# A change to a kernel

A Trainium2 kernel in Tile for eight cores. Each change is traced through the code before it is run; then its result is given, and at the end why.

## The inputs

From the reference program:

~~~python
D_MODEL = 2048
BATCH = 1
SEQ = 512
DEPTH = 1
D_SSD = D_MODEL // 2
D_ATT = D_MODEL // 4
D_SC = D_MODEL // 4
D_MIX = D_SSD + D_ATT + D_SC
SSD_HEAD_DIM = 64
SSD_HEADS = D_SSD // SSD_HEAD_DIM
SSD_GROUPS = 2
SSD_HEADS_PER_GROUP = SSD_HEADS // SSD_GROUPS
SSD_STATE = 128
SSD_CONV = 4
SSD_CHUNK = 128
SSD_CONV_DIM = D_SSD + 2 * SSD_GROUPS * SSD_STATE
ATT_HEAD_DIM = 64
ATT_HEADS = D_ATT // ATT_HEAD_DIM
IDX_HEADS = 8
IDX_DIM = 64
TOPK_MAX = 256
Q_BLOCK = 128
REL_BUCKETS = 32
REL_MAX_DIST = 128
SC_GROUPS = 8
SC_CONV = 3
D_FF = 5632
FFN_CONV = 3
NORM_EPS = 1e-6
IN_SIZES = (D_SSD, SSD_CONV_DIM, SSD_HEADS,
            D_ATT, D_ATT, D_ATT,
            IDX_HEADS * IDX_DIM, IDX_DIM, IDX_HEADS,
            D_SC, D_SC, D_SC)
D_IN_PROJ = (D_SSD + SSD_CONV_DIM + SSD_HEADS + 3 * D_ATT
             + IDX_HEADS * IDX_DIM + IDX_DIM + IDX_HEADS + 3 * D_SC)
kernel_name = "hybrid_ssd_dsa_shortconv_block"
~~~

The reference program's inputs, by name, type and shape, before any split over the cores:

~~~text
x: bfloat16 [1, 512, 2048]
norm_mix: bfloat16 [1, 2048]
w_in: bfloat16 [1, 2048, 6232]
ssd_conv_w: bfloat16 [1, 4, 1536]
ssd_conv_b: bfloat16 [1, 1536]
ssd_dt_bias: bfloat16 [1, 16]
ssd_a_log: bfloat16 [1, 16]
ssd_d: bfloat16 [1, 16]
ssd_norm: bfloat16 [1, 1024]
att_q_norm: bfloat16 [1, 64]
att_k_norm: bfloat16 [1, 64]
rel_bias: bfloat16 [32, 8]
sc_conv_w: bfloat16 [1, 3, 512]
w_out: bfloat16 [1, 2048, 2048]
norm_ffn: bfloat16 [1, 2048]
ffn_w_gate: bfloat16 [1, 2048, 5632]
ffn_w_up: bfloat16 [1, 2048, 5632]
ffn_conv_w: bfloat16 [1, 3, 5632]
ffn_w_down: bfloat16 [1, 5632, 2048]
~~~

## The kernel

This version passes the check below. Parts that the changes do not touch are left out, as marked.

~~~python
import contextlib
import math
import ml_dtypes
import numpy as np
import concourse.bass as bass
import concourse.tile as tile
from concourse import mybir
BF = mybir.dt.bfloat16
F32 = mybir.dt.float32
ACTF = mybir.ActivationFunctionType
ALU = mybir.AluOpType
AX = mybir.AxisListType
# ... lines 13 to 15 left out
NEG = -1e30
O_Z, O_XS, O_B, O_C, O_DT = 0, 1024, 2048, 2304, 2560
O_Q, O_K, O_V, O_QI, O_KI, O_W = 2576, 3088, 3600, 4112, 4624, 4688
O_SB, O_SC, O_SH = 4696, 5208, 5720
def input_shard_spec():
    return {
# ... lines 22 to 26 left out
        "sc_conv_w": (None, None, ALL),
# ... lines 28 to 37 left out
        np.log(np.maximum(n, 16).astype(np.float32) / np.float32(16)) / np.float32(math.log(8.0)) * np.float32(16)
    ).astype(np.int32)
    return np.where(n < 16, n, np.minimum(large, 31))
def _bf(a):
    return np.ascontiguousarray(a, dtype=np.float32).astype(ml_dtypes.bfloat16)
def _constants(nc):
    c = {}
    p = np.arange(128)
    wide = np.zeros((128, 816), np.float32)
    wide[:, 0:128] = np.eye(128)
    wide[:, 128:256] = (p[:, None] <= p[None, :])
    wide[:, 256:384] = (p[:, None] // 64 == p[None, :] // 64) / 64.0
    wide[:, 384:512] = 1.0
    wide[:96, 512:560] = (np.arange(96)[:, None] % 48 == np.arange(48)[None, :])
    wide[:, 560:688] = np.eye(128)[::-1]
    wide[:, 688:816] = np.eye(128) * NEG
    c["bfc"] = nc.inline_tensor(_bf(wide), name="c_bf")
    m2 = np.zeros((128, 129), np.float32)
    m2[:, 0:128] = (p[:, None] % 64 == p[None, :] % 64)
    m2[:, 128] = EPS
    c["m2"] = nc.inline_tensor(m2, name="c_m2")
    f = np.zeros((128, 136), np.float32)
    f[:, 0:128] = (p[:, None] <= p[None, :])
    for r in range(96):
        for h in range(8):
            f[r, 128 + h] = float(h % 2 == r // 48)
    c["f32c"] = nc.inline_tensor(f, name="c_f32")
    f = np.zeros((10, 128 * 3 + 10), np.float32)
    f[0:4, 0:128] = 1.0 / 512
    f[4:8, 128:256] = 1.0 / 512
    f[0:8, 256:384] = 1.0 / 2048
    f[:, 384:394] = np.eye(10)
    c["gm"] = nc.inline_tensor(f, name="c_gm")
    oh = np.zeros((32, 512), np.float32)
    dist = 511 - np.arange(512)
    oh[_bucket(dist), np.arange(512)] = 1.0
    c["onehot"] = nc.inline_tensor(_bf(oh), name="c_onehot")
    m = np.zeros((8, 48, 512), np.float32)
    for core in range(8):
        for b in range(3):
            for i in range(16):
                q = 128 * (b + 1) + 16 * core + i
                m[core, b * 16 + i, q + 1:] = NEG
    c["cmask"] = nc.inline_tensor(_bf(m.reshape(8 * 48, 512)), name="c_cmask")
    return c
def kernel(tc, ins, outs):
    nc = tc.nc
    con = _constants(nc)
    pid = nc.sync.partition_id()
    grp = pid // 4
    grp_pe = nc.tensor.partition_id() // 4
    V, S, G, T = nc.vector, nc.scalar, nc.gpsimd, nc.tensor
    stack = contextlib.ExitStack()
    P = stack.enter_context(tc.sbuf_pool(name="persist", bufs=1))
    psum = stack.enter_context(tc.psum_pool(name="psum", bufs=1))
    x = ins["x"][0]
    win = ins["w_in"][0].rearrange("(k p) c -> p k c", p=128)
    info = {
        False: mybir.DependencyInfo(mybir.DependencyClass.NoSync, mybir.DependencyReason.DATA),
        True: mybir.DependencyInfo(mybir.DependencyClass.Sync, mybir.DependencyReason.DATA),
    }
    def after(later, *earlier, sync=False):
        for e in earlier:
            tc.add_manual_dep(later.ins, e.ins.name, info[sync], reason="order")
        return later
    dma = nc.sync.dma_start
    bulk = []
    def load(out, in_, gate=None):
        d = dma(out=out, in_=in_)
        if len(bulk) >= 3:
            after(d, bulk[-3], sync=True)
        if gate is not None:
            after(d, gate, sync=True)
        bulk.append(d)
        return d
    bfc = P.tile([128, 816], BF, name="bfc")
    m2c = P.tile([128, 129], F32, name="m2c")
    f32c = P.tile([128, 136], F32, name="f32c")
    gmc = P.tile([10, 394], F32, name="gmc")
    sm = P.tile([128, 21], BF, name="sm")
# ... lines 118 to 124 stand in the diff
    w5 = P.tile([128, 16, 128], BF, name="w5")
    wo = P.tile([128, 16, 256], BF, name="wo")
    x1T = P.tile([128, 2, 512], BF, name="x1T")
    ident, trib, blk, ones, dup48, flip, negI = (
        bfc[:, 0:128], bfc[:, 128:256], bfc[:, 256:384], bfc[:, 384:512], bfc[0:96, 512:560],
        bfc[:, 560:688], bfc[:, 688:816])
    epsc = m2c[:, 128:129]
    trif = f32c[:, 0:128]
    stack.enter_context(tc.manual_schedule(engines={mybir.EngineType.PE, mybir.EngineType.SP}))
    phase1 = contextlib.ExitStack()
    A = phase1.enter_context(tc.sbuf_pool(name="phase1", bufs=1))
    scratch = phase1.enter_context(tc.tile_pool(name="dram", bufs=1, space=bass.MemoryType.DRAM))
    NB = {"acc": 4, "s": 2, "t": 2}
    def bank(tag, shape, dt=F32):
        return psum.tile(shape, dt, tag=tag, bufs=NB[tag], name="ps_" + tag)
    def f2k(shape, name):
        return A.tile(shape, F32, name=name, tag="f2k", bufs=5)
    pre0 = S.preload_act_table_set("natural_log_exp_and_others")
    G.memset(sm[:], 0.0)
    G.memset(sm2[:], 0.0)
    hT = A.tile([128, 2, 8, 512], BF, name="hT")
    qir = A.tile([72, 8, 48], BF, name="qir")
    bcr = A.tile([128, 4, 512], BF, name="bcr")
    mkr = A.tile([128, 3, 512], BF, name="mkr")
    ysr = A.tile([128, 8, 512], BF, name="ysr")
    ssr = A.tile([8, 512], F32, name="ssr")
    m2r = A.tile([128, 8, 512], BF, name="m2r")
# ... lines 152 to 166 stand in the diff
    sem = list(cc.sems)
    def send(n, out, in_, wait=True, acquire=None, **kw):
        cc.remote_dma_broadcast_einops(out, in_, remote_sem=sem[n], **kw)
        if wait:
            cc.wait_inc(sem[n], 16, acquire=[acquire if acquire is not None else out])
    def wload(name, cols, gate=None):
        w = A.tile([128, 16, sum(n for _, n in cols)], BF, name=name, tag="w", bufs=3)
        o = 0
        for off, n in cols:
            load(w[:, :, o:o + n], win[:, :, off if isinstance(off, slice) else bass.ds(off, n)], gate=gate)
            o += n
        return w
    wQ = wload("wQ", [(O_QI + pid * 64, 64), (slice(O_W, O_W + 8), 8), (O_DT + pid * 2, 2)])
    sq = A.tile([128, 1024], BF, name="sq", tag="e2k", bufs=4)
    sx = A.tile([128, 1], F32, name="sx")
    S.activation(sq[:], xo[:], ACTF.Square, accum_out=sx[:])
    pss = bank("s", [128, 1])
    T.matmul(pss[:], lhsT=m2c[:, 0:128], rhs=sx[:], start=True, stop=True)
    rst = A.tile([128, 1], F32, name="rst")
    S.activation(rst[:], pss[:], ACTF.Ln, bias=epsc, scale=1.0 / 2048)
    S.activation(rst[:], rst[:], ACTF.Exp, scale=-0.5)
    hh = A.tile([128, 1024], BF, name="hh", tag="e2k", bufs=4)
    hS = A.tile([128, 2, 8, 64], BF, name="hS")
    for q in range(2):
        cs = slice(512 * q, 512 * q + 512)
        V.scalar_tensor_tensor(hh[:, cs], xo[:, cs], rst[:], gB[:, cs], ALU.mult, ALU.mult)
        tph = bank("t", [128, 4, 128], BF)
        for j in range(4):
            T.transpose(tph[:, j, :], hh[:, 512 * q + 128 * j:512 * q + 128 * j + 128], ident)
        hv = hS[:, q].rearrange("p (h j) t -> p h j t", h=2)
# ... lines 197 to 203 stand in the diff
    dtb = A.tile([128, 2], BF, name="dtb")
    alog = A.tile([128, 2], BF, name="alog")
# ... lines 206 to 232 stand in the diff
    wX = wload("wX", [(O_XS + pid * 128, 128)])
    wZ = wload("wZ", [(O_Z + pid * 128, 128)])
    wS = wload("wS", [(O_SB + pid * 64, 64), (O_SC + pid * 64, 64)])
    xc = A.tile([128, 4, 256], BF, name="xc")
    load(xc[:], x[:, bass.ds(pid * 256, 256)].rearrange("(b p) c -> p b c", p=128))
    dma(out=sm2[:, 0:2], in_=ins["norm_ffn"][0].rearrange("(t p) -> p t", p=128))
    fv = ins["ffn_conv_w"][0].rearrange("t c -> c t")
    for i in range(3):
        dma(out=sm2[:, 2 + i:17 + i:3], in_=fv[0:640, i].rearrange("(j p) -> p j", p=128))
    dma(out=sm2[0:64, 17:20], in_=fv[640:704, :])
    wout = ins["w_out"][0]
    for hf in range(2):
        load(wo[:, 4 * hf:4 * hf + 4, :], wout[512 * hf:512 * hf + 512, :].rearrange("(k p) c -> p k c", p=128))
    load(wo[0:64, 8:16, :], wout[1024:1536, :].rearrange("(k p) c -> p k c", p=64))
    load(wo[64:128, 8:16, :], wout[1536:2048, :].rearrange("(k p) c -> p k c", p=64))
    gw = ins["ffn_w_gate"][0].rearrange("(k p) c -> p k c", p=128)
    uw = ins["ffn_w_up"][0].rearrange("(k p) c -> p k c", p=128)
    for hf in range(8):
        ks = slice(2 * hf, 2 * hf + 2)
        load(wg[:, ks, :], gw[:, ks, 0:640])
        load(wu[:, ks, :], uw[:, ks, 0:640])
    for hf in range(2):
# ... lines 255 to 268 stand in the diff
    accQ = proj(wQ, 74)
# ... lines 270 to 276 stand in the diff
    kix = A.tile([64, 512], BF, name="kix")
    vT = A.tile([128, 512], BF, name="vT")
    S.copy(kix[:], accA[0:64])
    V.tensor_copy(vT[64:128, :], accA[64:128])
    dps = bank("s", [128, 4, 10])
    for b in range(4):
        T.transpose(dps[:, b, :], wdt[:, 128 * b:128 * b + 128], gmc[:, 384:394])
    dt = A.tile([128, 4, 2], F32, name="dt")
    t1 = A.tile([128, 4, 2], F32, name="t1")
    acol = A.tile([128, 2], F32, name="acol")
    V.tensor_tensor(dt[:], dps[:, :, 8:10], dtb[:, None, :].to_broadcast([128, 4, 2]), ALU.add)
    V.scalar_tensor_tensor(t1[:], dt[:], -1.0, dt[:], ALU.mult, ALU.min)
# ... lines 289 to 297 stand in the diff
    T.matmul(wps[:], lhsT=w2[64:72].rearrange("p d t -> p (d t)"), rhs=ident[64:72, 64:72], start=True, stop=True)
    w8 = A.tile([96, 4, 2], F32, name="w8")
    V.tensor_tensor(w8[:].rearrange("p j e -> p (j e)"), wps[:], f32c[0:96, 128:136], ALU.mult)
    wse = A.tile([96, 4], F32, name="wse")
    V.tensor_reduce(wse[:], w8[:], AX.X, ALU.add)
    lw = A.tile([96, 4, 48], BF, name="lw")
    V.tensor_tensor(lw[:], dup48[:, None, :].to_broadcast([96, 4, 48]), wse[:, :, None].to_broadcast([96, 4, 48]), ALU.mult)
    rel = A.tile([96, 4, 512], BF, name="rel", tag="e4k")
    for j in range(4):
        rp = bank("s" if j % 2 else "t", [96, 512])
        T.matmul(rp[:], lhsT=qir[0:64, 2 * j:2 * j + 2, :].rearrange("p a t -> p (a t)"), rhs=kix[:], start=True, stop=True)
        if j % 2:
# ... lines 310 to 320 stand in the diff
    V.tensor_copy(sc[0:48, :], scp[:, 0:256])
    S.copy(sc[64:112, :], scp[:, 256:512])
    S.copy(sf[:], scp[:])
    bcs = A.tile([64, 512], BF, name="bcs")
    S.copy(bcs[:], accD[0:64])
    send(3, bcr[:], bcs[:], repeat="R (s i) f -> S (R i) s f", sizes={"s": 4, "i": 16})
    shs = A.tile([128, 512], BF, name="shs")
    S.copy(shs[64:128], accD[64:128])
    G.tensor_copy(smf[:], sm[:])
    G.tensor_copy(smf2[:], sm2[:])
    diag = A.tile([128, 15, 128], BF, name="diag")
    G.tensor_tensor(diag[:, 0:12, :], ident[:, None, :].to_broadcast([128, 12, 128]), sm[:, 0:12, None].to_broadcast([128, 12, 128]), ALU.mult)
    G.tensor_tensor(diag[:, 12:15, :], ident[:, None, :].to_broadcast([128, 3, 128]), sm[:, 18:21, None].to_broadcast([128, 3, 128]), ALU.mult)
    best = A.tile([128, 128], F32, name="best")
    for r in range(16):
        bs = best[0:112, 8 * r:8 * r + 8]
        V.max(bs, sc[0:112, :])
        if r < 15:
            V.match_replace(sc[0:112, :], bs, sc[0:112, :], -3e38)
    bB = A.tile([48, 128], F32, name="bB")
    V.tensor_copy(bB[:], best[64:112, :])
    mm_ = A.tile([48, 128], F32, name="mm_")
    V.tensor_tensor(mm_[:], best[0:48, :], bB[:, ::-1], ALU.max)
    thr = A.tile([48, 1], F32, name="thr")
    V.tensor_reduce(thr[:], mm_[:], AX.X, ALU.min)
    eq = A.tile([48, 512], BF, name="eq")
    cnt = A.tile([48, 1], F32, name="cnt")
    pre = f2k([48, 512], "pre")
    mk = A.tile([48, 512], BF, name="mk")
    V.tensor_scalar(eq[:], sf[:], thr[:], None, ALU.is_equal)
    V.tensor_scalar(mm_[:], mm_[:], thr[:], 0.0, ALU.is_equal, ALU.add, accum_out=cnt[:])
    V.tensor_tensor_scan(pre[:], eq[:], eq[:], 0.0, ALU.add, ALU.max)
    V.scalar_tensor_tensor(eq[:], pre[:], cnt[:], eq[:], ALU.is_le, ALU.mult)
    V.scalar_tensor_tensor(mk[:], sf[:], thr[:], eq[:], ALU.is_le, ALU.subtract)
    send(4, mkr[:], mk[:], repeat="R (b i) f -> S (R i) b f", sizes={"b": 3, "i": 16})
    aps = bank("s", [128, 4, 2])
    T.matmul(aps[:].rearrange("p c h -> p (c h)"), lhsT=trif, rhs=da[:].rearrange("p c h -> p (c h)"), start=True, stop=True)
    acs = A.tile([128, 4, 2], F32, name="acs")
# ... lines 359 to 366 stand in the diff
        for c in range(4):
            T.matmul(ab[:, 128 * c:128 * c + 128], lhsT=dab[:, 2 * c + h, :], rhs=trif, start=True, stop=True)
        exps.append(S.activation(Eh[:, h, :], ab[:], ACTF.Exp))
        sg = f2k([128, 512], "sg")
        for c in range(4):
            S.activation(sg[:, 128 * c:128 * c + 128], ab[:, 128 * c:128 * c + 128], ACTF.Relu, bias=acs[:, c, h:h + 1], scale=-1.0)
        exps.append(S.activation(Lh[:, h, :], sg[:], ACTF.Exp, scale=-1.0))
    ecol = A.tile([128, 2, 4], F32, name="ecol")
    G.tensor_copy(ecol[:], Eh[:].rearrange("p h (c l) -> p h c l", c=4)[:, :, :, 127])
# ... lines 376 to 381 stand in the diff
    S.activation(qr[:], qps[:], ACTF.Ln, bias=epsc)
    exps.append(S.activation(qr[:], qr[:], ACTF.Exp, scale=-0.5))
    qkf = A.tile([128, 1], F32, name="qkf")
    G.tensor_scalar(qkf[0:64], smf[0:64, 17:18], 0.125, None, ALU.mult)
    G.tensor_copy(qkf[64:128], smf[64:128, 17:18])
    qc = A.tile([128, 512], F32, name="qc", tag="e2k", bufs=4)
    S.activation(qc[:], accC[:], ACTF.Copy, scale=qkf[:])
    qn = A.tile([64, 512], BF, name="qn")
    kn = A.tile([64, 512], BF, name="kn")
    G.tensor_tensor(qn[:], qc[0:64], qr[0:64], ALU.mult)
    G.tensor_tensor(kn[:], qc[64:128], qr[64:128], ALU.mult)
    silus = []
    def conv_silu(j, src, name):
        acc = bank("acc", [128, 512])
        for i, d in enumerate((0, 1, 2, 3)):
            T.matmul(acc[:, d:512], lhsT=diag[:, 4 * j + 3 - d, :], rhs=src(512 - d), start=(i == 0), stop=(i == 3))
        o = A.tile([128, 512], BF, name=name)
# ... lines 399 to 407 stand in the diff
    accZ = proj(wZ, 128)
# ... lines 409 to 435 stand in the diff
    cbm = A.tile([128, 4, 128], BF, name="cbm")
    V.tensor_tensor(cbm[:], cbp[:], trib[:, None, :].to_broadcast([128, 4, 128]), ALU.mult)
    tb = bank("t", [128, 4, 128], BF)
    for c in range(3):
        T.transpose(tb[:, c, :], BT[:, 128 * c:128 * c + 128], ident)
    Bt = A.tile([128, 3, 128], BF, name="Bt")
    S.copy(Bt[:], tb[:, 0:3, :])
    tx = bank("t", [128, 4, 128], BF)
    for c in range(4):
        T.transpose(tx[:, c, :], XT[:, 128 * c:128 * c + 128], ident)
    xdt = A.tile([128, 8, 64], BF, name="xdt")
    V.tensor_tensor(xdt[:], tx[:].rearrange("p c (h d) -> p (c h) d", h=2), dt[:].rearrange("p c h -> p (c h)")[:, :, None].to_broadcast([128, 8, 64]), ALU.mult)
    xdd = A.tile([128, 4, 2, 64], BF, name="xdd")
    Lv = Lh[:].rearrange("p h (c l) -> p h c l", c=4)
    Gh = A.tile([128, 2, 512], BF, name="Gh")
    for h in range(2):
        G.tensor_tensor(Eh[:, h, :], CT[:], Eh[:, h, :], ALU.mult)
# ... lines 453 to 458 stand in the diff
    hst = A.tile([128, 3, 128], F32, name="hst")
    hbf = A.tile([128, 3, 128], BF, name="hbf")
    V.tensor_copy(hst[:, 0, :], stp[:, 0, :])
    for c in (1, 2):
        for h in range(2):
# ... lines 464 to 469 stand in the diff
        for c in range(4):
            ts = slice(128 * c, 128 * c + 128)
            T.matmul(yps[hs, ts], lhsT=xdt[:, 2 * c + h, :], rhs=Gh[:, h, ts], start=True, stop=(c == 0))
            if c:
                T.matmul(yps[hs, ts], lhsT=hbf[:, c - 1, hs], rhs=Ch[:, h, ts], start=False, stop=True)
    yf = f2k([128, 512], "yf")
    V.scalar_tensor_tensor(yf[:], XT[:], smf[:, 15:16], yps[:], ALU.mult, ALU.add)
    V.tensor_tensor(yf[:], yf[:], zs[:], ALU.mult)
    ysq = A.tile([128, 512], BF, name="ysq")
    ysg = A.tile([128, 512], BF, name="ysg")
    V.tensor_scalar(ysg[:], yf[:], smf[:, 16:17], None, ALU.mult)
    S.activation(ysq[:], yf[:], ACTF.Square)
    send(5, ysr[:], ysg[:], repeat="R p f -> S p R f")
    ysp = bank("s", [1, 512])
    T.matmul(ysp[:], lhsT=ones[:, 0:1], rhs=ysq[:], start=True, stop=True)
# ... lines 485 to 510 stand in the diff
        V.tensor_reduce(nm[:], lp[:, :nk], AX.X, ALU.max, negate=True)
        pe = f2k([128, 512], "pe")
        sm_ = A.tile([128, 1], F32, name=f"sm{b}")
        after(S.activation(pe[:, :nk], lp[:, :nk], ACTF.Exp, bias=nm[:], accum_out=sm_[:]), pre1)
        V.reciprocal(sm_[:], sm_[:])
        pb = A.tile([128, 512], BF, name=f"pb{b % 2}")
        V.tensor_scalar(pb[:, :nk], pe[:, :nk], sm_[:], None, ALU.mult)
        tp = bank("t", [128, 4, 128], BF)
        for c in range(b + 1):
            T.transpose(tp[:, c, :], pb[:, 128 * c:128 * c + 128], ident)
# ... lines 521 to 531 stand in the diff
        rl = f2k([128, 512], "rl")
        rg = A.tile([128, 512], BF, name=f"rg{g}")
        after(S.activation(rl[:], rp[:], ACTF.Ln, bias=epsc), pre1)
        S.activation(rg[:], rl[:], ACTF.Exp, scale=-0.5)
        V.tensor_tensor(ysr[:, 4 * g:4 * g + 4, :], ysr[:, 4 * g:4 * g + 4, :], rg[:, None, :].to_broadcast([128, 4, 512]), ALU.mult)
    x1o = A.tile([128, 2, 512], BF, name="x1o", tag="e2k", bufs=4)
    x1q = A.tile([128, 2, 512], BF, name="x1q", tag="e2k", bufs=4)
    s2p = bank("s", [1, 512])
    accs = [bank("acc", [128, 512]) for _ in range(2)]
    for ct in range(2):
        cs = slice(128 * ct, 128 * ct + 128)
        for k in range(8):
# ... lines 544 to 565 stand in the diff
    wd = B.tile([128, 44, 256], BF, name="wd")
    wdma = lambda out, in_: after(dma(out=out, in_=in_), s2i, sync=True)
    wdv = ins["ffn_w_down"][0].rearrange("(r c) n -> c r n", r=8)
    for j in range(5):
        wdma(out=wd[:, 8 * j:8 * j + 8, :], in_=wdv[128 * j:128 * j + 128, :, :])
    wd5 = ins["ffn_w_down"][0].rearrange("(r c) n -> r c n", r=8)
    for s_ in range(4):
        wdma(out=wd[:, 40 + s_, :], in_=wd5[:, 640 + 16 * s_:656 + 16 * s_, :])
    actr = [B.tile([128, 8, 512], BF, name=f"actr{j}") for j in range(5)]
    actr.append(B.tile([128, 4, 512], BF, name="actr5"))
    F = [B.tile([128, 8, 256], BF, name=f"F{b}") for b in range(4)]
# ... lines 577 to 585 stand in the diff
    r2 = B.tile([128, 512], F32, name="r2")
    def wsel(w, j):
        return lambda k: w[:, k, 128 * j:128 * j + 128]
    def gate_up(js):
        acc, todo = {}, []
        for j in js:
            if j < 5:
                acc[j] = (bank("acc", [128, 512]), bank("acc", [128, 512]))
                todo += [(acc[j][0], wsel(wg, j)), (acc[j][1], wsel(wu, j))]
            else:
# ... lines 596 to 613 stand in the diff
            ups = acc[j][1][0:n] if j < 5 else acc[j][0][64:128]
            gpad = gpads[j % 2]
            V.tensor_tensor(gpad[0:n, 2:514], gps, r2[0:n], ALU.mult)
            ga = B.tile([128, 512], F32, name=f"ga{j % 2}")
            fc = smf2[:, 2 + 3 * j:5 + 3 * j]
            V.tensor_scalar(ga[0:n], gpad[0:n, 0:512], fc[0:n, 0:1], None, ALU.mult)
            for i in (1, 2):
                V.scalar_tensor_tensor(ga[0:n], gpad[0:n, i:i + 512], fc[0:n, i:i + 1], ga[0:n], ALU.mult, ALU.add)
            gs = B.tile([128, 512], BF, name=f"gs{j % 2}")
            after(S.activation(gs[0:n], ga[0:n], ACTF.Silu), gate_up.r2exp)
            us = B.tile([128, 512], BF, name=f"us{j % 2}")
            V.tensor_tensor(us[0:n], ups, r2[128 - n:128], ALU.mult)
            ac = B.tile([128, 512], BF, name=f"ac{j % 3}")
            V.tensor_tensor(ac[0:n], us[0:n], gs[0:n], ALU.mult)
            if j < 5:
                cc.remote_dma_broadcast_einops(actr[j][:], ac[:], remote_sem=sem[j], repeat="R p f -> S p R f")
            else:
                cc.remote_dma_broadcast_einops(actr[j][:], ac[0:64], remote_sem=sem[j], repeat="R (s i) f -> S (R i) s f", sizes={"s": 4, "i": 16})
    gate_up((0, 1))
    for j in range(2, 6):
        gate_up((j,))
    for j in range(6):
        cc.wait_inc(sem[j], 16, acquire=[actr[j][:]])
    op = [bank("s" if b < 2 else "t", [128, 256]) for b in range(4)]
    out = outs[0][0]
    def down(b, js):
        bs = slice(128 * b, 128 * b + 128)
        for j in js:
            for r in range(8 if j < 5 else 4):
                T.matmul(op[b][:], lhsT=actr[j][:, r, bs], rhs=wd[:, 8 * j + r, :], start=(j == 0 and r == 0), stop=(j == 5 and r == 3))
                if j == 0 and r == 0:
                    for ct in range(2):
                        T.matmul(op[b][:, 128 * ct:128 * ct + 128], lhsT=x1T[:, ct, bs], rhs=ident, start=False, stop=False)
        if js[-1] == 5:
            fb = B.tile([128, 256], BF, name=f"fb{b}")
            (V.tensor_copy if b % 2 else S.copy)(fb[:], op[b][:])
            cc.remote_dma_broadcast_einops(F[b][:], fb[:], remote_sem=sem[6 + b], repeat="R p f -> S p R f")
    down(0, range(5))
    down(1, range(5))
    down(0, (5,))
    down(1, (5,))
    down(2, range(6))
    down(3, range(6))
    for b in range(4):
        cc.wait_inc(sem[6 + b], 16, acquire=[F[b][:]])
        dma(out=out[128 * b:128 * b + 128, :].rearrange("p (r c) -> p r c", r=8), in_=F[b][:])
    stack.close()
~~~

## The check

Each version is built for the chip and then run in the instruction-level simulator with its race detector on. The run must end, and the outputs must be finite and agree with the reference within bounds. A version can fail by a data race, a semaphore race, a deadlock, NaN or inf, wrong values, a read of memory that it has not written, or a refusal by the build. The simulator fills memory that was never written with NaN and refuses most reads of bytes that still belong to an earlier tile. Tile gives a tile its slot at its first write; tiles of one tag take their slots in the order in which the code first writes them, while other ready work may be reordered; a deadlock over slots is found when the kernel is built.

## Change 1, to the kernel above

~~~diff
--- before.py
+++ after.py
@@ -118,7 +118,7 @@
     smf = P.tile([128, 21], F32, name="smf")
     sm2 = P.tile([128, 20], BF, name="sm2")
     smf2 = P.tile([128, 20], F32, name="smf2")
-    x1g = P.tile([128, 8, 2, 512], BF, name="x1g")
+    x1g = P.tile([128, 2, 8, 512], BF, name="x1g")
     ss2r = P.tile([8, 512], F32, name="ss2r")
     wg = P.tile([128, 16, 640], BF, name="wg")
     wu = P.tile([128, 16, 640], BF, name="wu")
@@ -152,15 +152,17 @@
     xo = A.tile([128, 1024], BF, name="xo", tag="e2k", bufs=4)
     gB = A.tile([128, 1024], BF, name="gB", tag="e2k", bufs=4)
     for h in range(2):
-        dma(out=xo[64 * h:64 * h + 64, :], in_=x[bass.ds(pid * 64, 64), 1024 * h:1024 * h + 1024])
+        dma(out=xo[64 * h:64 * h + 64, :].rearrange("t (q c) -> t q c", q=2),
+            in_=x[bass.ds(pid * 64, 64), :].rearrange("t (q h c) -> t h q c", q=2, h=2)[:, h])
     dma(out=m2c[:], in_=con["m2"][:, :])
     for h in range(2):
-        dma(out=gB[64 * h:64 * h + 64, :], in_=ins["norm_mix"][0:1, 1024 * h:1024 * h + 1024].to_broadcast([64, 1024]))
+        dma(out=gB[64 * h:64 * h + 64, :].rearrange("t (q c) -> t q c", q=2),
+            in_=ins["norm_mix"][0:1, :].rearrange("o (q h c) -> o h q c", q=2, h=2)[:, h].to_broadcast([64, 2, 512]))
     dma(out=bfc[:, 0:128], in_=con["bfc"][:, 0:128])
     cc = tc.collective(
         replica_groups=GROUPS,
         shared_outs=[hT[:], qir[:], bcr[:], mkr[:], ysr[:], ssr[:], m2r[:], x1g[:], ss2r[:]],
-        sems=11,
+        sems=14,
     )
     cstack = contextlib.ExitStack()
     cc = cstack.enter_context(cc)
@@ -197,7 +199,10 @@
         cp = [(V.tensor_copy if h else S.copy)(hv[:, h], tph[:, :, 64 * h:64 * h + 64]) for h in range(2)]
         send(q, hT[:, q], hS[:, q].rearrange("p k t -> p (k t)"), repeat="R p f -> S p R f")
     gate = cp[1]
-    wA = wload("wA", [(slice(O_KI, O_KI + 64), 64), (O_V + pid * 64, 64)], gate=gate)
+    wA = A.tile([128, 16, 128], BF, name="wA", tag="w", bufs=3)
+    for q in range(2):
+        for o, c in ((0, O_KI), (64, O_V + pid * 64)):
+            load(wA[:, 8 * q:8 * q + 8, o:o + 64], win[:, 8 * q:8 * q + 8, bass.ds(c, 64)], gate=gate)
     relb = A.tile([32, 1], BF, name="relb")
     onehot = A.tile([32, 512], BF, name="onehot")
     cmask = A.tile([48, 512], BF, name="cmask")
@@ -206,27 +211,26 @@
     sdma = nc.scalar.dma_start
     dma(out=f32c[:], in_=con["f32c"][:, :])
     dma(out=gmc[:], in_=con["gm"][:, :])
-    dma(out=bfc[:, 128:816], in_=con["bfc"][:, 128:816])
     dma(out=dtb[:], in_=ins["ssd_dt_bias"][0:1, :].to_broadcast([128, 2]))
     dma(out=alog[:], in_=ins["ssd_a_log"][0:1, :].to_broadcast([128, 2]))
+    dma(out=bfc[:, 128:816], in_=con["bfc"][:, 128:816])
+    scv = ins["ssd_conv_w"][0].rearrange("t c -> c t")
+    sbv = ins["ssd_conv_b"].rearrange("o c -> c o")
+    for j, off in ((1, 1024 + grp * 128), (2, 1280 + grp * 128), (0, pid * 128)):
+        dma(out=sm[:, 4 * j:4 * j + 4], in_=scv[bass.ds(off, 128), :])
+    dma(out=sm[64:128, 18:21], in_=ins["sc_conv_w"][0].rearrange("t c -> c t"))
     wD = A.tile([128, 16, 128], BF, name="wD", tag="w", bufs=3)
     load(wD[:, :, 64:128], win[:, :, bass.ds(O_SH + pid * 64, 64)])
     dma(out=cmask[:], in_=con["cmask"][bass.ds(pid * 48, 48), :])
     for s_ in range(4):
         load(wD[:, :, 16 * s_:16 * s_ + 16], win[:, :, bass.ds(O_B + 128 * s_ + pid * 16, 16)])
-    scv = ins["ssd_conv_w"][0].rearrange("t c -> c t")
-    sbv = ins["ssd_conv_b"].rearrange("o c -> c o")
     dma(out=relb[:], in_=ins["rel_bias"][:, :])
     dma(out=onehot[:], in_=con["onehot"][:, :])
-    for j, off in ((1, 1024 + grp * 128), (2, 1280 + grp * 128)):
-        dma(out=sm[:, 4 * j:4 * j + 4], in_=scv[bass.ds(off, 128), :])
+    for j, off in ((1, 1024 + grp * 128), (2, 1280 + grp * 128), (0, pid * 128)):
         dma(out=sm[:, 12 + j:13 + j], in_=sbv[bass.ds(off, 128), :])
     wC = wload("wC", [(O_Q + pid * 64, 64), (O_K + pid * 64, 64)])
     dma(out=sm[0:64, 17:18], in_=ins["att_q_norm"].rearrange("o d -> d o"))
     dma(out=sm[64:128, 17:18], in_=ins["att_k_norm"].rearrange("o d -> d o"))
-    dma(out=sm[:, 0:4], in_=scv[bass.ds(pid * 128, 128), :])
-    dma(out=sm[:, 12:13], in_=sbv[bass.ds(pid * 128, 128), :])
-    dma(out=sm[64:128, 18:21], in_=ins["sc_conv_w"][0].rearrange("t c -> c t"))
     for h in range(2):
         dma(out=sm[64 * h:64 * h + 64, 15:16], in_=ins["ssd_d"][0:1, h:h + 1].to_broadcast([64, 1]))
     dma(out=sm[:, 16:17], in_=ins["ssd_norm"].rearrange("o c -> c o"))
@@ -255,14 +259,11 @@
         ks = slice(8 * hf, 8 * hf + 8)
         load(w5[:, ks, 0:64], gw[:, ks, 640:704])
         load(w5[:, ks, 64:128], uw[:, ks, 640:704])
-    def proj(w, m):
-        acc = bank("acc", [128, 512])
-        n = 0
-        for q in range(2):
-            for kk in range(8):
-                k = (kk // 4) * 8 + 4 * q + kk % 4
-                T.matmul(acc[:m], lhsT=w[:, k, :], rhs=hT[:, q, :, 64 * kk:64 * kk + 64], start=(n == 0), stop=(n == 15))
-                n += 1
+    def proj(w, m, acc=None, ks=(0, 16)):
+        if acc is None:
+            acc = bank("acc", [128, 512])
+        for k in range(*ks):
+            T.matmul(acc[:m], lhsT=w[:, k, :], rhs=hT[:, k // 8, :, 64 * (k % 8):64 * (k % 8) + 64], start=(k == 0), stop=(k == 15))
         return acc
     own = lambda a: a.rearrange("p (b s i) -> p b s i", b=4, s=8)[:, 1:4]
     ownd = lambda a: a.rearrange("p s (b i) -> p b s i", b=3)
@@ -270,7 +271,7 @@
     aS = A.tile([72, 8, 48], BF, name="aS")
     wdt = f2k([10, 512], "wdt")
     V.tensor_copy(ownd(aS[64:72]), own(accQ[64:72]))
-    S.copy(ownd(aS[0:64]), own(accQ[0:64]))
+    aSq = S.copy(ownd(aS[0:64]), own(accQ[0:64]))
     send(2, qir[:], aS[:], rearrange="R p S f -> S p R f")
     V.tensor_copy(wdt[:], accQ[64:74])
     accA = proj(wA, 128)
@@ -289,9 +290,11 @@
     S.activation(t1[:], t1[:], ACTF.Exp)
     S.activation(t1[:], t1[:], ACTF.Ln, bias=1.0)
     V.scalar_tensor_tensor(dt[:], dt[:], 0.0, t1[:], ALU.max, ALU.add)
-    S.activation(acol[:], alog[:], ACTF.Exp)
+    after(S.activation(acol[:], alog[:], ACTF.Exp), aSq)
     da = A.tile([128, 4, 2], F32, name="da")
     V.scalar_tensor_tensor(da[:], dt[:], -1.0, acol[:, None, :].to_broadcast([128, 4, 2]), ALU.mult, ALU.mult)
+    dab = A.tile([128, 8, 128], F32, name="dab", tag="e4k")
+    G.tensor_copy(dab[:], da[:].rearrange("p c h -> p (c h)")[:, :, None].to_broadcast([128, 8, 128]))
     w2 = A.tile([72, 2, 48], BF, name="w2")
     V.tensor_copy(w2[64:72], qir[64:72, 0:1, :].to_broadcast([8, 2, 48]))
     wps = bank("s", [96, 8])
@@ -310,11 +313,12 @@
             V.tensor_scalar(rel[:, j, :], rp[:], 0.0, None, ALU.max)
         else:
             S.activation(rel[:, j, :], rp[:], ACTF.Relu)
-    accD = proj(wD, 128)
+    accD = proj(wD, 128, ks=(0, 4))
     scp = bank("acc", [48, 512])
     T.matmul(scp[:], lhsT=ident[0:48, 0:48], rhs=cmask[:], start=True, stop=False)
     for j in range(4):
         T.matmul(scp[:], lhsT=lw[:, j, :], rhs=rel[:, j, :], start=False, stop=(j == 3))
+    proj(wD, 128, accD, (4, 16))
     sc = A.tile([128, 256], F32, name="sc")
     sf = f2k([48, 512], "sf")
     G.memset(sc[:], NEG)
@@ -359,8 +363,6 @@
     V.tensor_copy(acs[:], aps[:])
     Eh = A.tile([128, 2, 512], BF, name="Eh")
     Lh = A.tile([128, 2, 512], BF, name="Lh")
-    dab = A.tile([128, 8, 128], F32, name="dab", tag="e4k")
-    G.tensor_copy(dab[:], da[:].rearrange("p c h -> p (c h)")[:, :, None].to_broadcast([128, 8, 128]))
     exps = []
     for h in range(2):
         ab = bank("s", [128, 512])
@@ -376,6 +378,19 @@
     accC = proj(wC, 128)
     qsq = A.tile([128, 512], BF, name="qsq")
     S.activation(qsq[:], accC[:], ACTF.Square)
+    accX = proj(wX, 128)
+    xpre = A.tile([128, 512], BF, name="xpre")
+    S.copy(xpre[:], accX[:])
+    rps = bank("s", [1, 512])
+    T.matmul(rps[:], lhsT=relb[:], rhs=onehot[:], start=True, stop=True)
+    grow = A.tile([1, 640], BF, name="grow")
+    G.memset(grow[:], NEG)
+    S.copy(grow[:, 0:512], rps[:])
+    gd = scratch.tile([1, 640], BF, name="gd")
+    sdma(out=gd[:], in_=grow[:])
+    Tz = A.tile([128, 512], BF, name="Tz")
+    gda = gd[:]
+    sdma(out=Tz[:], in_=bass.AP(gda.tensor, gda.offset, [[1, 128], [1, 512]]))
     qps = bank("s", [128, 512])
     T.matmul(qps[:], lhsT=blk, rhs=qsq[:], start=True, stop=True)
     qr = f2k([128, 512], "qr")
@@ -399,9 +414,6 @@
         silus.append(after(S.activation(o[:], acc[:], ACTF.Silu, bias=smf[:, 12 + j:13 + j]), *exps))
         return o
     bsrc = lambda s0: (lambda n: bcr[:, bass.ds(grp_pe + s0, 1), 0:n].rearrange("p s t -> p (s t)"))
-    accX = proj(wX, 128)
-    xpre = A.tile([128, 512], BF, name="xpre")
-    S.copy(xpre[:], accX[:])
     BT = conv_silu(1, bsrc(0), "BT")
     CT = conv_silu(2, bsrc(2), "CT")
     XT = conv_silu(0, lambda n: xpre[:, 0:n], "XT")
@@ -409,27 +421,7 @@
     zs = A.tile([128, 512], BF, name="zs")
     silus.append(after(S.activation(zs[:], accZ[:], ACTF.Silu), *exps))
     pre1 = after(S.preload_act_table_set("natural_log_exp_and_others"), *silus)
-    rps = bank("s", [1, 512])
-    T.matmul(rps[:], lhsT=relb[:], rhs=onehot[:], start=True, stop=True)
-    grow = A.tile([1, 640], BF, name="grow")
-    G.memset(grow[:], NEG)
-    S.copy(grow[:, 0:512], rps[:])
-    gd = scratch.tile([1, 640], BF, name="gd")
-    sdma(out=gd[:], in_=grow[:])
-    Tz = A.tile([128, 512], BF, name="Tz")
-    gda = gd[:]
-    sdma(out=Tz[:], in_=bass.AP(gda.tensor, gda.offset, [[1, 128], [1, 512]]))
-    m2 = A.tile([128, 512], BF, name="m2")
-    accS = proj(wS, 128)
-    sbs = A.tile([128, 512], BF, name="sbs")
-    scm = A.tile([128, 512], BF, name="scm")
-    S.copy(sbs[64:128], accS[0:64])
-    V.tensor_tensor(scm[64:128], accS[64:128], shs[64:128], ALU.mult)
-    scc = bank("s", [128, 512])
-    for i, d in enumerate((0, 1, 2)):
-        T.matmul(scc[64:128, d:512], lhsT=diag[64:128, 14 - d, 64:128], rhs=scm[64:128, 0:512 - d], start=(i == 0), stop=(i == 2))
-    V.tensor_tensor(m2[64:128, :], scc[64:128], sbs[64:128], ALU.mult)
-    cbp = bank("s", [128, 4, 128])
+    cbp = bank("acc", [128, 4, 128])
     for c in range(4):
         ts = slice(128 * c, 128 * c + 128)
         T.matmul(cbp[:, c, :], lhsT=BT[:, ts], rhs=CT[:, ts], start=True, stop=True)
@@ -453,6 +445,8 @@
         V.tensor_tensor(xdd[:, :, h, :], xdt[:].rearrange("p (c h) d -> p c h d", h=2)[:, :, h, :], Lv[:, h, :, 127:128].to_broadcast([128, 4, 64]), ALU.mult)
         V.tensor_tensor(Gh[:, h, :], cbm[:].rearrange("p c l -> p (c l)"), Lh[:, h, :], ALU.mult)
     Ch = Eh
+    m2 = A.tile([128, 512], BF, name="m2")
+    accS = proj(wS, 128, ks=(0, 8))
     stp = bank("s", [128, 3, 128])
     for c in range(3):
         T.matmul(stp[:, c, :], lhsT=Bt[:, c, :], rhs=xdd[:, c].rearrange("p h d -> p (h d)"), start=True, stop=True)
@@ -464,6 +458,11 @@
             hs = slice(64 * h, 64 * h + 64)
             V.scalar_tensor_tensor(hst[:, c, hs], hst[:, c - 1, hs], ecol[:, h, c:c + 1], stp[:, c, hs], ALU.mult, ALU.add)
     S.copy(hbf[:], hst[:])
+    proj(wS, 128, accS, (8, 16))
+    sbs = A.tile([128, 512], BF, name="sbs")
+    scm = A.tile([128, 512], BF, name="scm")
+    S.copy(sbs[64:128], accS[0:64])
+    V.tensor_tensor(scm[64:128], accS[64:128], shs[64:128], ALU.mult)
     yps = bank("s", [128, 512])
     for h in range(2):
         hs = slice(64 * h, 64 * h + 64)
@@ -485,26 +484,36 @@
     yss = f2k([1, 512], "yss")
     S.copy(yss[:], ysp[:])
     send(6, ssr[:], yss[:], repeat="R p f -> S (R p) f")
+    scc = bank("s", [128, 512])
+    for i, d in enumerate((0, 1, 2)):
+        T.matmul(scc[64:128, d:512], lhsT=diag[64:128, 14 - d, 64:128], rhs=scm[64:128, 0:512 - d], start=(i == 0), stop=(i == 2))
+    V.tensor_tensor(m2[64:128, :], scc[64:128], sbs[64:128], ALU.mult)
     tv = bank("t", [128, 4, 64], BF)
     for c in range(4):
         T.transpose(tv[:, c, :], vT[64:128, 128 * c:128 * c + 128], ident[64:128, 64:128])
     vt = A.tile([128, 4, 64], BF, name="vt")
     S.copy(vt[:], tv[:])
     lps = {}
-    for b in (0, 3, 2, 1):
+    for b in range(4):
         nk = 128 * (b + 1)
         lps[b] = bank("acc", [128, 512])
         T.matmul(lps[b][:, :nk], lhsT=qn[:, 128 * b:128 * b + 128], rhs=kn[:, :nk], start=True, stop=False)
         T.matmul(lps[b][:, :nk], lhsT=flip, rhs=Tz[:, 384 - 128 * b:512], start=False, stop=(b == 0))
     ops_ = bank("s", [64, 512])
-    for b in (3, 2, 1):
+    for b in (1, 2, 3):
         nk = 128 * (b + 1)
         T.matmul(lps[b][:, :nk], lhsT=negI, rhs=mkr[:, b - 1, :nk], start=False, stop=True)
     def pv(b, pt):
         for c in range(b + 1):
             T.matmul(ops_[:, 128 * b:128 * b + 128], lhsT=vt[:, c, :], rhs=pt[:, c, :], start=(c == 0), stop=(c == b))
+    def put(b, pt):
+        pv(b, pt)
+        if b % 2:
+            th = slice(256 * (b // 2), 256 * (b // 2) + 256)
+            V.tensor_copy(m2[0:64, th], ops_[:, th])
+            send(7 + b // 2, m2r[:, :, th], m2[:, th], repeat="R p f -> S p R f")
     late = None
-    for b in (0, 3, 2, 1):
+    for b in range(4):
         nk = 128 * (b + 1)
         lp = lps[b]
         nm = A.tile([128, 1], F32, name=f"nm{b}")
@@ -521,11 +530,9 @@
         pt = A.tile([128, 4, 128], BF, name=f"pt{b % 2}")
         (V.tensor_copy if b in (0, 2) else S.copy)(pt[:, 0:b + 1, :], tp[:, 0:b + 1, :])
         if late:
-            pv(*late)
+            put(*late)
         late = (b, pt)
-    pv(*late)
-    V.tensor_copy(m2[0:64, :], ops_[:])
-    send(7, m2r[:], m2[:], repeat="R p f -> S p R f")
+    put(*late)
     for g in range(2):
         rp = bank("t", [128, 512])
         T.matmul(rp[:], lhsT=gmc[0:8, 128 * g:128 * g + 128], rhs=ssr[:], start=True, stop=True)
@@ -544,22 +551,26 @@
             T.matmul(accs[ct][:], lhsT=wo[:, k, cs], rhs=ysr[:, k, :], start=(k == 0), stop=False)
         for b in range(4):
             T.matmul(accs[ct][:, 128 * b:128 * b + 128], lhsT=xc[:, b, cs], rhs=ident, start=False, stop=False)
+    for th in range(2):
+        ts = slice(256 * th, 256 * th + 256)
+        for ct in range(2):
+            cs = slice(128 * ct, 128 * ct + 128)
+            acc = accs[ct][:, ts]
+            for k in range(8, 16):
+                T.matmul(acc, lhsT=wo[:, k, cs], rhs=m2r[:, k - 8, ts], start=False, stop=(k == 15))
+            V.tensor_scalar(x1o[:, ct, ts], acc, smf2[:, ct:ct + 1], None, ALU.mult)
+            send(9 + 2 * th + ct, x1g[:, ct, :, ts], x1o[:, ct, ts], wait=False, repeat="R p f -> S p R f")
+            S.activation(x1q[:, ct, ts], acc, ACTF.Square)
+            S.copy(x1T[:, ct, ts], acc)
     for ct in range(2):
-        cs = slice(128 * ct, 128 * ct + 128)
-        acc = accs[ct]
-        for k in range(8, 16):
-            T.matmul(acc[:], lhsT=wo[:, k, cs], rhs=m2r[:, k - 8, :], start=False, stop=(k == 15))
-        V.tensor_scalar(x1o[:, ct, :], acc[:], smf2[:, ct:ct + 1], None, ALU.mult)
-        send(8 + ct, x1g[:, :, ct, :], x1o[:, ct, :], wait=False, repeat="R p f -> S p R f")
-        S.activation(x1q[:, ct, :], acc[:], ACTF.Square)
-        S.copy(x1T[:, ct, :], acc[:])
         T.matmul(s2p[:], lhsT=ones[:, 0:1], rhs=x1q[:, ct, :], start=(ct == 0), stop=(ct == 1))
     s2 = f2k([1, 512], "s2")
     s2i = V.tensor_copy(s2[:], s2p[:])
-    send(10, ss2r[:], s2[:], wait=False, repeat="R p f -> S (R p) f")
-    for ct in range(2):
-        cc.wait_inc(sem[8 + ct], 16, acquire=[x1g[:, :, ct, :]])
-    cc.wait_inc(sem[10], 16, acquire=[ss2r[:]])
+    send(13, ss2r[:], s2[:], wait=False, repeat="R p f -> S (R p) f")
+    for th in range(2):
+        for ct in range(2):
+            cc.wait_inc(sem[9 + 2 * th + ct], 16, acquire=[x1g[:, ct, :, 256 * th:256 * th + 256]])
+    cc.wait_inc(sem[13], 16, acquire=[ss2r[:]])
     cstack.close()
     phase1.close()
     B = stack.enter_context(tc.sbuf_pool(name="phase2", bufs=1, reuse_waits="tile"))
@@ -577,9 +588,10 @@
     cc = stack.enter_context(tc.collective(
         replica_groups=GROUPS, shared_outs=[a[:] for a in actr] + [f[:] for f in F], sems=10))
     sem = list(cc.sems)
-    def mm(acc, w, ct):
+    def mm(acc, w, ct, th=None):
+        ts = slice(0, 512) if th is None else slice(256 * th, 256 * th + 256)
         for r in range(8):
-            T.matmul(acc, lhsT=w(2 * r + ct), rhs=x1g[:, r, ct, :], start=(ct == 0 and r == 0), stop=(ct == 1 and r == 7))
+            T.matmul(acc[:, ts], lhsT=w(2 * r + ct), rhs=x1g[:, ct, r, ts], start=(ct == 0 and r == 0), stop=(ct == 1 and r == 7))
     gpads = [B.tile([128, 514], BF, name=f"gpad{i}") for i in range(2)]
     for gpad in gpads:
         G.memset(gpad[:, 0:2], 0.0)
@@ -596,18 +608,19 @@
                 acc[j] = (bank("acc", [128, 512]),)
                 todo += [(acc[j][0], wsel(w5, 0))]
         if js[0] == 0:
-            for a, w in todo:
-                mm(a[:], w, 0)
-            r2p = bank("s", [128, 512])
-            T.matmul(r2p[:], lhsT=gmc[0:8, 256:384], rhs=ss2r[:], start=True, stop=True)
-            after(S.activation(r2[:], r2p[:], ACTF.Ln, bias=epsc), pre1)
-            gate_up.r2exp = S.activation(r2[:], r2[:], ACTF.Exp, scale=-0.5)
-            for a, w in todo:
-                mm(a[:], w, 1)
+            for th in range(2):
+                for ct in range(2):
+                    if th and ct:
+                        r2p = bank("s", [128, 512])
+                        T.matmul(r2p[:], lhsT=gmc[0:8, 256:384], rhs=ss2r[:], start=True, stop=True)
+                        after(S.activation(r2[:], r2p[:], ACTF.Ln, bias=epsc), pre1)
+                        gate_up.r2exp = S.activation(r2[:], r2[:], ACTF.Exp, scale=-0.5)
+                    for a, w in todo:
+                        mm(a, w, ct, th)
         else:
             for a, w in todo:
                 for ct in range(2):
-                    mm(a[:], w, ct)
+                    mm(a, w, ct)
         for j in js:
             n = 128 if j < 5 else 64
             gps = acc[j][0][0:n]
~~~

### Trace

1. The hunks in order.
- `x1g` becomes [128, 2, 8, 512] in `P`, with unchanged bytes.
- `xo` and `gB` are loaded through a `(q h c)` view, and the collective goes from 11 to 14 semaphores.
- `wA` is loaded in four pieces, still under tag `w`.
- The small loads into `sm` and `bfc` are reordered on the SP queue.
- `proj` takes `acc` and `ks`, and k becomes linear.
- `aSq` is named, and the `acol` Exp is placed after it.
- `dab` (tag `e4k`) moves from after `acs` to right after `da`.
- `accD` is split around `scp`.
- `accX`, `rps`, `grow`, `gd` and `Tz` move up before `qps`.
- `cbp` goes from tag `s` to `acc`; `accS` is split around `stp`, and `scc` moves after send 6.
- Attention runs b = 0..3, and `m2r` goes out in halves on sems 7 and 8.
- `x1g` goes out in four pieces on sems 9 to 12, and `ss2r` on 13.
- `mm` gains `th` and reads `x1g[:, ct, r, ts]`.

2. Column mapping. Is hT still the right layout? `xo` rows 64h.. hold column 1024q + 512h + c at position 512q + c. The transpose of piece j of q is copied to `hv[:, h]`, which is index 4h + j of `hS[:, q]`. That is global column 128(8q + 4h + j). `proj` reads `hT[:, k // 8, :, 64 * (k % 8)...]`: k=0 gives q 0, offset 0; k=6 gives q 0, offset 384 (h=1, j=2, columns 768..); k=15 gives q 1, offset 448. All agree with `w[:, k]`. `gB` uses the same view, so the layout closes.

3. Semaphores. Sends use 0,1 (hT), 2, 3, 4, 5, 6, then `7 + b // 2` = 7, 8, then `9 + 2 * th + ct` = 9..12, then 13. The highest index is 13 of 14. Each receives one broadcast and one wait of 16, so no two sends share one.

4. Weight loads, tag `w`, three slots: wQ, wA, wD, wC, wX, wZ, wS. wC needs wQ released (accQ), wX needs accA done, wZ needs accD done, and wS needs accC done. The SP queue is in code order. relb, onehot and the `sm` loads still precede wC, so accX and rps need nothing behind the wZ wait. This closes.

5. PSUM tag `acc`, four slots: accQ, accA, accD, scp, accC, accX, BT, CT, XT, accZ, cbp, accS, lps0..3, accs. cbp takes the slot of BT's accumulator, freed by its Silu. lps2 takes cbp's, freed by `cbm`; lps3 takes accS's, freed by `sbs` and `scm`. None of these waits on a later matmul. Tag `s`, from aps to s2p: aps, ab0, ab1, rps, qps, stp, yps, ysp, scc, ops_, s2p. Each predecessor two back has its readers fed by earlier PE work, as far as the printed lines show.

6. SBUF tag `e4k`. Two tiles carry it: `rel = A.tile([96, 4, 512], BF, name="rel", tag="e4k")` and `dab = A.tile([128, 8, 128], F32, name="dab", tag="e4k")`. Each is 4096 bytes per partition. Neither passes `bufs`, and the pool is `tc.sbuf_pool(name="phase1", bufs=1)`. The tags with more slots (`w`, `f2k`, `e2k`) state `bufs` in their calls. So `e4k` has one slot.

7. Who writes that slot first? Before the change, `rel` is written in the j loop and read by the `scp` matmuls; `dab` is written after `acs`, so it waits only for `scp`. After the change, `G.tensor_copy(dab[:], da...)` stands directly after `da`, ahead of `w2`, `wps`, `wse`, `lw` and the j loop that writes `rel`. First writes within a tag follow code order, so `dab` takes the slot and `rel` must wait for its release.

8. When is `dab` released? Its printed readers are `T.matmul(ab[:, ...], lhsT=dab[:, 2 * c + h, :], rhs=trif, ...)`, for h = 0, 1 and c = 0..3. The last is h=1, c=3, reading `dab[:, 7, :]`. These stand after the `aps` matmul, which stands after the whole `scp` group.

9. Could the scheduler hoist those matmuls? `tc.manual_schedule(engines={mybir.EngineType.PE, mybir.EngineType.SP})` covers PE, so its instructions stay in code order. Matmuls also start and complete in program order by the Trainium skill's TensorE page. On PE the order is wps, rp j=0..3, accD k=0..3, `scp` with `cmask`, `scp` with `rhs=rel[:, j, :]`, accD k=4..15, then aps, then ab.

10. The cycle by hand. The j=0 rp matmul runs into tag `t`, and `S.activation(rel[:, 0, :], rp[:], ACTF.Relu)` needs the `e4k` slot held by `dab`. That slot needs the eight ab matmuls done. Those stand behind `T.matmul(scp[:], lhsT=lw[:, 0, :], rhs=rel[:, 0, :])`, which needs `rel` written. PE would stop even earlier, at rp j=2: it takes a `t` bank under `NB["t"] = 2`, and rp j=0 is not evacuated if its bank is the one needed. Either way the chain rel write → dab release → ab matmul → scp matmul → rel write closes on itself.

11. Could another slot escape it? Lines 206 to 232 and 359 to 366 appear in the diff and show no second `e4k` size. The remaining omitted ranges appear in the diff or are unseen, and nothing printed gives the tag more slots. A later omitted tile of this tag would not help the order.

12. Attention halves. Is `ops_` read before it is written? The put calls come as put(0), put(1) with the copy of 0:256 and send 7, put(2), put(3) with the copy of 256:512 and send 8. Columns 0..255 come from pv(0) and pv(1), each with its own start. `m2[64:128]` is written before, after `scc`. This closes.

13. `accs` halves. Does a V or S read of columns 0..255 collide with PE writing columns 256..511 in that bank? The th=1 matmuls on `accs[0]` follow those reads in the code, and Tile orders same-bank pairs of different engines. `start=False` throughout adds to bits set by k=0. The four x1g pieces are all waited for before phase 2.

14. `mm` halves. For th=0, ct=0 starts columns 0..255 and ct=1 stops them. For th=1, `start` clears the bank's bits but not its data, by the skill's PSUM page, and the first half needs no more adds. The index `w(2 * r + ct)` with `x1g[:, ct, r, ts]` matches the send layout `[:, ct, R, ts]`. This closes.

15. Weighing. The layouts, semaphores and PSUM banks hold. The one fault is the `e4k` inversion: `dab` takes the single slot before `rel`, while PE order makes its release depend on `rel`. It does not depend on timing, because first-write order and PE order are both fixed. The forecast is a deadlock over slots, found when the kernel is built.

Verdict before the run: it deadlocks (chance of passing: 4 in 100).

### Result

The version deadlocked.

~~~text
concourse.bass_interp.DeadlockException: Deadlock detected!
Tile wZ_222 (needed by I-223, InstDMACopy from kernel.py::106) is waiting for a slot of tag 'w' of pool 'phase1' (bufs=3); all of that tag's slots are held by wC_212, wD_200, wX_220.
Tile rel_331 (needed by I-334, InstActivation from kernel.py::315) is waiting for a slot of tag 'e4k' of pool 'phase1' (bufs=1); all of that tag's slots are held by dab_319.
If the tiles on a line above must be live at the same time, raise bufs= for their tag or give some of them another tag.
Core 0, ins I-225, InstDMACopy from kernel.py::106 deadlocked waiting for instruction I-223, InstDMACopy from kernel.py::106 to start in instruction I-225
Core 0, ins I-226, InstDMACopy from kernel.py::106 deadlocked waiting for instruction I-225, InstDMACopy from kernel.py::106 to start in instruction I-226
Core 0, ins I-229, InstDMACopy from kernel.py::242 deadlocked waiting for instruction I-228, InstDMACopy from kernel.py::106 to start in instruction I-229
Core 0, ins I-230, InstDMACopy from kernel.py::245 deadlocked waiting for instruction I-229, InstDMACopy from kernel.py::242 to start in instruction I-230
Core 0, ins I-231, InstDMACopy from kernel.py::245 deadlocked waiting for instruction I-230, InstDMACopy from kernel.py::245 to start in instruction I-231
Core 0, ins I-232, InstDMACopy from kernel.py::245 deadlocked waiting for instruction I-231, InstDMACopy from kernel.py::245 to start in instruction I-232
Core 0, ins I-233, InstDMACopy from kernel.py::246 deadlocked waiting for instruction I-232, InstDMACopy from kernels/tile_ow
~~~

## Trying a fix

Steps 6 to 10 found it: tag 'e4k' (bufs=1) is held by dab_319 while rel_331 waits, for I-334 at line 315. The wZ_222 line follows from it: wD_200 is read by matmuls behind the rel reader on PE. The message is cut after I-233. The moved `G.tensor_copy(dab[:], ...)` is at fault; with one slot and this PE order it must follow rel. A second slot costs 4096 bytes per partition, more than the printed tiles appear to leave.

~~~diff
--- before.py
+++ after.py
@@ -294,6 +294,4 @@
     da = A.tile([128, 4, 2], F32, name="da")
     V.scalar_tensor_tensor(da[:], dt[:], -1.0, acol[:, None, :].to_broadcast([128, 4, 2]), ALU.mult, ALU.mult)
-    dab = A.tile([128, 8, 128], F32, name="dab", tag="e4k")
-    G.tensor_copy(dab[:], da[:].rearrange("p c h -> p (c h)")[:, :, None].to_broadcast([128, 8, 128]))
     w2 = A.tile([72, 2, 48], BF, name="w2")
     V.tensor_copy(w2[64:72], qir[64:72, 0:1, :].to_broadcast([8, 2, 48]))
@@ -320,4 +318,6 @@
         T.matmul(scp[:], lhsT=lw[:, j, :], rhs=rel[:, j, :], start=False, stop=(j == 3))
     proj(wD, 128, accD, (4, 16))
+    dab = A.tile([128, 8, 128], F32, name="dab", tag="e4k")
+    G.tensor_copy(dab[:], da[:].rearrange("p c h -> p (c h)")[:, :, None].to_broadcast([128, 8, 128]))
     sc = A.tile([128, 256], F32, name="sc")
     sf = f2k([48, 512], "sf")
~~~

`rel` is now written first in the one slot; its last printed readers, the `scp` matmuls, wait for nothing of `dab`. The ab matmuls follow later on PE, so the cycle is gone, and wD frees its slot for wZ. `dab` still comes earlier than in the kernel before the change, and no space is added. What stays open is a fault that this deadlock hid in the halved sends, the reordered attention or the split accumulations, partly over left-out lines. Chance of passing: 85 in 100.

The patched version stopped with an error in the simulator.

~~~text
concourse.bass_interp.WorkerFailure: Worker process crashed during simulation: 1 (exit code 1), 2 (exit code 1), 3 (exit code 1), 6 (exit code 1), 8 (exit code 1)
Worker 1 raised RuntimeError: I-824: start=False matmul into ps_acc_774 outside an open accumulation group in that PSUM bank (none started, already stopped, or the data belongs to another group): missing start=True?
(The other workers' errors are in this exception's `raised`, and on stderr.)
~~~

### A second try, on top of the first

The 'e4k' deadlock is gone; a fault that it hid shows. I-824 is a start=False matmul into ps_acc_774, outside an open group. Each `accs` bank is opened over 512 columns at k=0. In the th=0 pass, `stop=(k == 15)` on 256 columns ends that group, and th=1 adds with start=False. Counting fits: tiles 774 and 775, 24 matmuls I-776 to I-799, then 8 matmuls and likely four other instructions per ct, which puts th=1, ct=0 at I-824. The halved stop set it off. A repair can give each half its own group without a start that clears a live sum. Four 256-column banks do so, where moving the stop would leave reads inside an open group. The other split accumulations, `accD`, `accS` and `mm`, pair start and stop correctly.

~~~diff
--- before.py
+++ after.py
@@ -545,16 +545,18 @@
     x1q = A.tile([128, 2, 512], BF, name="x1q", tag="e2k", bufs=4)
     s2p = bank("s", [1, 512])
-    accs = [bank("acc", [128, 512]) for _ in range(2)]
+    accs = [bank("acc", [128, 256]) for _ in range(4)]
     for ct in range(2):
         cs = slice(128 * ct, 128 * ct + 128)
-        for k in range(8):
-            T.matmul(accs[ct][:], lhsT=wo[:, k, cs], rhs=ysr[:, k, :], start=(k == 0), stop=False)
-        for b in range(4):
-            T.matmul(accs[ct][:, 128 * b:128 * b + 128], lhsT=xc[:, b, cs], rhs=ident, start=False, stop=False)
+        for th in range(2):
+            acc = accs[2 * ct + th]
+            for k in range(8):
+                T.matmul(acc[:], lhsT=wo[:, k, cs], rhs=ysr[:, k, 256 * th:256 * th + 256], start=(k == 0), stop=False)
+            for b in range(2):
+                T.matmul(acc[:, 128 * b:128 * b + 128], lhsT=xc[:, 2 * th + b, cs], rhs=ident, start=False, stop=False)
     for th in range(2):
         ts = slice(256 * th, 256 * th + 256)
         for ct in range(2):
             cs = slice(128 * ct, 128 * ct + 128)
-            acc = accs[ct][:, ts]
+            acc = accs[2 * ct + th][:]
             for k in range(8, 16):
                 T.matmul(acc, lhsT=wo[:, k, cs], rhs=m2r[:, k - 8, ts], start=False, stop=(k == 15))
~~~

Each bank now has one start at k=0 and one stop at k=15, and its readers come after the stop. Tag `acc` has four slots; the four tiles take those of `lps`, whose softmax reads feed transposes that stand earlier on PE, so no slot waits in a cycle. Phase 2 takes the slots after the x1 reads. The sum per column keeps its order. Phase 2 with its halved `mm` may not have run yet, and that is the main risk left. Chance of passing: 87 in 100.

The patched version passed the check.

The run confirms both patches in the simulator; the patched version was not run on a chip. The e4k patch cures its deadlock and gives up the early `dab` copy beside the indexer. The four-bank patch cures the group fault for the check, at 40 matmuls where 24 stood before `m2r` and all four `acc` banks. On a chip the stop flag has no observable effect, and the th=1 adds would find their bits set by k=0; so the four-bank patch only quiets the check there. Moving the stop to th=1 was not tried.

## Why change 1 failed

Slots: pool `phase1` gives a tag without `bufs` one slot, and tiles of a tag are first written in code order. Before the change `rel` came first and `dab` after `scp`.

Groups: in this kernel a stop over all 128 partitions, on any columns, closes the whole bank's group for the check, so a later start=False matmul there is refused until a start opens a new group. Before the change each `accs` bank had one stop, at its full-width last matmul.

On a chip. The build stops while the instructions are being ordered, so no program exists and nothing reaches a chip.

The trace in hindsight. Steps 6 to 10 decided the deadlock.

Step 10 is false in part: "PE would stop even earlier, at rp j=2". Tag `t` has two banks and only j=0 and j=2 use it in the loop, so rp j=2 can take the second bank while j=0 holds the first. PE goes on to accD k=0..3 and stops in the `scp` group, at the first matmul that reads `rel`. The cycle is unaffected.

Step 13 missed the second fault. It looked at the written-bits, where `start=False` does add on a chip, and not at the stop of the th=0 half, which closes the group of the bank for the check. So step 15 is false where it says "The one fault is the `e4k` inversion" and that the PSUM banks hold. Step 13 is also loose where it says the `x1g` pieces are "all waited for before phase 2": `cc.wait_inc` only declares the counts, and the later matmuls that read `x1g` wait for them.

Step 14 holds: in `mm` each half has its own start and stop, and the patched version passed with it.

Step 11 rested on left-out lines; the message settles that the tag had no second slot. Step 5 left the unprinted matmuls open.

Step 4 is false in part: not all the `sm` loads precede wC. Those of columns 15, 16 and 17 (`ssd_d`, `ssd_norm`, `att_q_norm`, `att_k_norm`) stand after it. They still stand ahead of wX and wZ, so the step's conclusion holds.

To carry over. When a tile's first write is moved ahead of another tile of the same tag, count the tag's slots and check on the fixed PE order whether the earlier tile's last reader stands behind a reader of the later one. When an accumulation is split into column halves, check that each half in a bank has its own start and stop and that the two groups are not open at once, since the second start clears the bits of the whole bank on the quadrants it writes, or that the one stop comes after every add in that bank and before its reads.
